# A change to a kernel

A Trainium2 kernel in Tile. Each change is traced through the code before it is run; then its result is given, and at the end why.

## The inputs

From the reference program:

~~~python
D_MODEL = 1024
BATCH = 1
SEQ = 512
DEPTH = 1
GRID_W = 64
CTX_LEN = 256
NA_HEADS = 8
NA_HEAD_DIM = 64
NA_WIN_ROWS = 8
NA_WIN_COLS = 16
GDN_HEADS = 4
GDN_HEAD_DIM = 128
GDN_CONV = 5
GDN_CHUNK = 64
D_FF = 2816
N_MOD = 9
ROPE_THETA = 10000.0
LN_EPS = 1e-6
NORM_EPS = 1e-6
DEEPNORM_ALPHA = (2 * DEPTH) ** 0.25
DEEPNORM_BETA = (8 * DEPTH) ** -0.25
NA_W = NA_HEADS * NA_HEAD_DIM
GDN_W = GDN_HEADS * GDN_HEAD_DIM
IN_SIZES = (NA_W, NA_W, NA_W, 3 * GDN_W, GDN_W, 2 * GDN_HEADS, 2 * GDN_HEADS, D_MODEL, D_MODEL)
kernel_name = 'hybrid_natten_gdn_macaron_dit_layer'
_drawn_inputs = setup_inputs
def setup_inputs(seed: int = 0) -> dict:
    key = jax.random.key(seed)
    ks = jax.random.split(key, 22)
    f32 = jnp.float32
    def nrm(k, shape, scale=1.0):
        return jax.random.normal(k, shape, f32) * scale
    n_in = sum(IN_SIZES)
    dt = jnp.exp(jax.random.uniform(ks[14], (DEPTH, 2, GDN_HEADS), f32, math.log(1e-3), math.log(1e-1)))
    return {
        'x': nrm(ks[0], (BATCH, SEQ, D_MODEL)),
        'c': nrm(ks[1], (BATCH, D_MODEL)),
        'ctx': nrm(ks[2], (BATCH, CTX_LEN, D_MODEL)),
        'c_ctx': nrm(ks[3], (D_MODEL,)),
        'w_ada': nrm(ks[4], (DEPTH, D_MODEL, N_MOD * D_MODEL), 0.5 * D_MODEL ** -0.5),
        'b_ada': nrm(ks[5], (DEPTH, N_MOD * D_MODEL), 0.02),
        'ln_g': 1.0 + nrm(ks[6], (DEPTH, 3, D_MODEL), 0.02),
        'ln_b': nrm(ks[7], (DEPTH, 3, D_MODEL), 0.02),
        'ffn1_w_in': nrm(ks[8], (DEPTH, D_MODEL, 2 * D_FF), D_MODEL ** -0.5),
        'ffn1_w_out': nrm(ks[9], (DEPTH, D_FF, D_MODEL), DEEPNORM_BETA * D_FF ** -0.5),
        'w_in': nrm(ks[10], (DEPTH, D_MODEL, n_in), D_MODEL ** -0.5),
        'na_rpb': nrm(ks[11], (DEPTH, NA_HEADS, 2 * NA_WIN_ROWS - 1, 2 * NA_WIN_COLS - 1), 0.1),
        'gdn_conv_w': nrm(ks[12], (DEPTH, GDN_CONV, 3 * GDN_W), GDN_CONV ** -0.5),
        'gdn_a_log': jnp.log(jax.random.uniform(ks[13], (DEPTH, 2, GDN_HEADS), f32, 1.0, 16.0)),
        'gdn_dt_bias': dt + jnp.log(-jnp.expm1(-dt)),
        'gdn_norm_w': 1.0 + nrm(ks[15], (DEPTH, GDN_HEAD_DIM), 0.02),
        'w_pa': nrm(ks[16], (DEPTH, NA_W, D_MODEL), NA_W ** -0.5),
        'w_pb': nrm(ks[17], (DEPTH, GDN_W, D_MODEL), GDN_W ** -0.5),
        'w_o': nrm(ks[18], (DEPTH, D_MODEL, D_MODEL), DEEPNORM_BETA * D_MODEL ** -0.5),
        'ffn2_w_in': nrm(ks[19], (DEPTH, D_MODEL, 2 * D_FF), D_MODEL ** -0.5),
        'ffn2_w_out': nrm(ks[20], (DEPTH, D_FF, D_MODEL), DEEPNORM_BETA * D_FF ** -0.5),
    }
def setup_inputs(seed=0):
    import zlib
    import numpy as np
    out = dict(_drawn_inputs(seed))
    spreads = {}
    factors = {'ctx': 5.743,
     'c_ctx': 3.452,
     'b_ada': 7.221,
     'na_rpb': 8.0,
     'gdn_a_log': 5.941,
     'gdn_dt_bias': 3.325,
     'gdn_norm_w': 8.0}
    for name, (base, spread) in spreads.items():
        noise = np.random.default_rng([zlib.crc32(name.encode()), seed]).standard_normal(out[name].shape)
        drawn = base * np.exp(spread * noise) if base else spread * noise
        out[name] = __import__('jax').numpy.asarray(drawn.astype(out[name].dtype))
    for name, factor in factors.items():
        out[name] = (out[name] * factor).astype(out[name].dtype)
    return out
~~~

## The kernel

This version passes the check below. Parts that the changes do not touch are left out, as marked.

~~~python
from contextlib import nullcontext
import math
from contextlib import ExitStack
import numpy as np
import concourse.bass as bass
import concourse.tile as tile
from concourse import mybir
F32 = mybir.dt.float32
F32R = mybir.dt.float32r
AF = mybir.ActivationFunctionType
ALU = mybir.AluOpType
AX = mybir.AxisListType.X
PSUM = bass.MemoryType.PSUM
DRAM = bass.MemoryType.DRAM
P = 128
D = 1024
KT = D // P
NX = 512
NCT = 256
NF = 22
HF = NF // 2
EPS = 1e-6
ALPHA = 2.0 ** 0.25
NEG = -1.0e30
NA_C0 = (0, 8, 24, 32)
FWD_CH = (0, 1, 2, 3, 4, 5)
BWD_CH = (1, 0, 5, 4, 3, 2)
MSTR = P * P + P
C_MF = 0
C_MB = 128
C_U = 256
C_L = 384
C_SL = 512
C_SF = 640
C_N = 768
SEC = {"qa": 0, "ka": 512, "va": 1024, "q": 1536, "k": 2048, "v": 2560, "z": 3072, "ab": 3584, "ga": 3600, "gb": 4624}
def _win_index():
    tiles, idx = [], {}
    for name, n in (("k", 4), ("v", 4), ("q", 4), ("va", 4), ("ka", 4), ("qa", 4), ("z", 4), ("ga", 8), ("gb", 8)):
        for m in range(n):
            idx[(name, m)] = len(tiles)
            tiles.append(SEC[name] + m * P)
    return tiles, idx
WIN_COLS, WIN_IDX = _win_index()
def body(ctx, tc, I, out, dbg=None):
    nc = tc.nc
    V, S, G, T = nc.vector, nc.scalar, nc.gpsimd, nc.tensor
    dbg = dbg or {}
    def pool(name, side="left", space=None):
        kw = dict(name=name, bufs=1, reuse_waits="tile")
        if space is not None:
            kw["space"] = space
        else:
            kw["side"] = side
        g = tc.tile_pool(**kw)
        st = ExitStack()
        p = st.enter_context(g)
        return p, st.close
    uid = [0]
    def tl(p, shape, tag, bufs=1, dt=F32):
        uid[0] += 1
        return p.tile(list(shape), dt, name=f"{tag}_{uid[0]}", tag=tag, bufs=bufs)
    def tt(e, o, a, b, op):
        e.tensor_tensor(o, a, b, op)
# ... lines 65 to 78 left out
    colc = tl(cp, [P, 72], "colc")
    marks = {}
    def rsqrt_eps(sp, src, n, scale=None, eng=G):
        ve = tl(sp, [P, n], f"ve{n}", 4)
        if scale is None:
            marks["ve"] = eng.tensor_scalar(ve[:], src, EPS, None, op0=ALU.add).ins
        else:
            G.tensor_scalar(ve[:], src, scale, EPS, op0=ALU.mult, op1=ALU.add)
        rs = tl(sp, [P, n], f"rs{n}", 4)
        G.tensor_tensor(rs[:], ve[:], mhalf[:, 0:n], ALU.pow)
        return rs
    def ln_stats(sp, src):
        st = tl(sp, [P, 2, 6], "bst", 4)
        V.bn_stats(st[:, 0, :], src[:, 0:512])
        V.bn_stats(st[:, 1, :], src[:, 512:1024])
        mv = tl(sp, [P, 2], "bmv", 4)
        V.bn_aggr(mv[:], st[:])
        return mv, rsqrt_eps(sp, mv[:, 1:2], 1, eng=V)
    def ln_norm(sp, dst, src, act=False, eng=V):
        mv, rs = ln_stats(sp, src)
        if act:
            nb = tl(sp, [P, 1], "nb", 4)
            marks["nb"] = V.tensor_scalar(nb[:], mv[:, 0:1], rs[:, 0:1], -1.0, op0=ALU.mult, op1=ALU.mult).ins
            marks["y"] = S.activation(dst, src[:], AF.Identity, bias=nb[:, 0:1], scale=rs[:, 0:1]).ins
        else:
            eng.tensor_scalar(dst, src[:], mv[:, 0:1], rs[:, 0:1], op0=ALU.subtract, op1=ALU.mult)
    def split(src, hi, lo, behind=()):
        with tc.issue_after(behind[0]) if behind and behind[0] else nullcontext():
            S.copy(hi, src)
        with tc.issue_after(behind[1]) if behind else nullcontext():
            marks["lo"] = V.tensor_tensor(lo, src, hi.bitcast(F32), ALU.subtract).ins
    def to_u(tp, pp, xn, uh, ul, c0, scale, shift, tag="u32", behind=()):
        u32 = tl(tp, [P, KT, P], tag)
        for hb in range(2):
# ... lines 113 to 119 left out
            ks = slice(hb * 4, hb * 4 + 4)
            split(u32[:, ks], uh[:, ks, c0:c0 + P], ul[:, ks, c0:c0 + P], behind)
        return u32
    class Stream:
        def __init__(self, wp, srcs, bufs, ahead):
            self.wp, self.srcs, self.bufs, self.ahead = wp, list(srcs), bufs, ahead
            self.q, self.i, self.extra, self.raw, self.behind = [], 0, {}, None, {}
        def fill(self, n):
            while len(self.q) < n and self.i < len(self.srcs):
                src, p, bufs, rp, rb = self.srcs[self.i], self.wp, self.bufs, self.wp, self.bufs
                if isinstance(src, tuple):
                    if src[1] not in self.extra:
                        return
                    p, bufs, rp, rb = self.extra[src[1]]
                    src = src[0]
                c = src.shape[-1]
                raw = self.raw() if self.raw else tl(rp, [P, D], "wr", rb)
                marks["raw"] = nc.sync.dma_start(raw[:, 0:c], src).ins
                hi = tl(p, [P, D], "wh", bufs, F32R)
                lo = tl(p, [P, D], "wl", bufs, F32R)
                split(raw[:, 0:c], hi[:, 0:c], lo[:, 0:c], self.behind.get(self.i, ()))
                self.q.append((hi, lo))
                self.i += 1
        def get(self, ahead=None):
            self.fill((self.ahead if ahead is None else ahead) + 1)
            return self.q.pop(0)
    def mm3(ps, wh, wl, uh, ul, nk=KT):
        for k in range(nk):
            mm3k(ps, wh, wl, uh, ul, k, nk)
    def mm3k(ps, wh, wl, uh, ul, k, nk=KT):
        a, b = wh[:, k * P:k * P + P], wl[:, k * P:k * P + P]
        T.matmul(ps, a, uh[:, k, :], start=(k == 0), stop=False)
        T.matmul(ps, a, ul[:, k, :], start=False, stop=False)
        marks["mm"] = T.matmul(ps, b, uh[:, k, :], start=False, stop=(k == nk - 1)).ins
    def down(pp, ws, hs, ntt, kl, pre=(), between=None, after=None, pieces=0, post=(), n=None):
        banks = [[tl(pp, [P, 512], "ps", 8) for _ in range(2)] for _ in range(ntt)]
        done = [0] * ntt
        def one(i, t, wh, wl, cols=((0, 0, 512), (1, 0, 512)), first=None, last=None):
            hh, hl = hs[i]
            if first is None:
                first, last = done[t] == 0, done[t] == nk - 1
                done[t] += 1
            sl = slice(t * P, (t + 1) * P)
            for j, (a, b) in enumerate(((hh, wh), (hh, wl), (hl, wh))):
                for d, c0, c1 in cols:
                    T.matmul(banks[t][d][:, c0:c1], a[:, sl], b[:, d * 512 + c0:d * 512 + c1], start=first and j == 0, stop=last and j == 2)
        nk = n or len(hs)
        n = nk - len(pre) - len(post)
# ... lines 168 to 177 left out
        if tail:
            for t in range(ntt):
                if pieces and t == ntt - 1:
                    n = 1024 // pieces
                    for c in range(0, 1024, n):
# ... lines 183 to 190 left out
    def to_row(t, pp, cols, row):
        ps = tl(pp, [8, P], "ps", 8)
        T.transpose(ps[:], cols, ident)
        S.activation(t[:], ps[:], AF.Copy, scale=0.5)
        nc.sync.dma_start(row, t[:])
    def bcast_row(dst, row):
        nc.sync.dma_start(dst[:], row.rearrange("k p -> (k p)")[None].broadcast_to([P, D]))
    def load_ln(p, i):
        g = tl(p, [P, D], "lng")
        b = tl(p, [P, D], "lnb")
        nc.sync.dma_start(g[:], I["ln_g"][i:i + 1, :].broadcast_to([P, D]))
        nc.sync.dma_start(b[:], I["ln_b"][i:i + 1, :].broadcast_to([P, D]))
        return g, b
    def post_ln(sp, t, g, b):
        mv, rs = ln_stats(sp, t)
        V.scalar_tensor_tensor(t[:], t[:], mv[:, 0:1], g[:], op0=ALU.subtract, op1=ALU.mult)
        marks["x2"] = V.scalar_tensor_tensor(t[:], t[:], rs[:, 0:1], b[:], op0=ALU.mult, op1=ALU.add).ins
    def ffn_unit(tp, pp, A, B, uh, ul, n, hh, hl):
        pa = tl(pp, [P, n], "ps", 8)
        pb = tl(pp, [P, n], "ps", 8)
        mm3(pa[:], A[0], A[1], uh, ul)
        mm3(pb[:], B[0], B[1], uh, ul)
        glu(tp, pa, pb, n, hh, hl)
    gated_by = [None]
    def glu(tp, pa, pb, n, hh, hl):
        s = tl(tp, [P, NX], "fs", 2)
        S.activation(s[:, 0:n], pa[:], AF.Silu)
        gated_by[0] = V.tensor_tensor(s[:, 0:n], s[:, 0:n], pb[:], ALU.mult).ins
        split(s[:, 0:n], hh[:, 0:n], hl[:, 0:n])
    def dot_cols(tp, raw, crow, col, c, alone=False):
        pr = raw if alone else tl(tp, [P, D], "adap")
        V.scalar_tensor_tensor(pr[:], raw[:], 1.0, crow, op0=ALU.mult, op1=ALU.mult, accum_out=col[:, c:c + 1])
    def spread_crow(pp, r, w):
        ps = [tl(pp, [P, 512], "ps", PSB[0]) for _ in range(2)]
        for d in range(2):
            T.matmul(ps[d][:], one_row[:], r[0:1, w, d * 512:(d + 1) * 512], start=True, stop=True)
        for d in range(2):
            S.activation(r[:, w, d * 512:(d + 1) * 512], ps[d][:], AF.Silu)
    def ada_gen(tps, raw_of, crow):
        for sec in range(2, 8):
            which = [(0, colx)] + ([(1, colc)] if sec < 5 else [])
            sl = slice(sec * 8, sec * 8 + 8)
            for k in range(KT):
                raw = raw_of[0]()
                nc.sync.dma_start(raw[:], I["w_adaT"][sec * KT + k])
                with tc.issue_after(marks["dot"]):
                    for w, col in which:
                        dot_cols(tps[0], raw, crow[:, w], col, sec * 8 + k, sec > 4)
# ... lines 239 to 245 left out
    def secs(col, s):
        return col[:, s * 8:s * 8 + 8]
    wp, close_wp = pool("w")
    WB = 2
# ... lines 250 to 254 left out
    CX = 384
# ... lines 256 to 269 left out
    def raw1():
        raws[0] += 1
        k = raws[0] % 5
        return tl(tp, [P, D], "wr") if k == 0 else tl(tp, [P, D], "ra", 2) if k > 2 else tl(wp, [P, D], "wr", WB)
    def rows(w, ks):
        return [w[k * P:(k + 1) * P, :] for k in ks]
    def tok_src(kind, t):
        return I["x" if kind == "x" else "ctx"][t * P:(t + 1) * P, :]
    xn = {"x": [], "c": []}
    def modulate_k(pp, kind, k):
# ... lines 280 to 291 left out
        S.activation(u32, ps[:], AF.Identity, bias=col[:, k:k + 1], scale=col[:, 8 + k:9 + k])
        split(u32, uh[:, k, c0:c0 + n], ul[:, k, c0:c0 + n])
    def order1():
        t = lambda fs: [I["up1"][2 * f + j] for f in fs for j in range(2)]
        dn = lambda a, b: rows(I["dn1"], range(a, b))
        o = t(range(F0, N1)) + t(range(N1)) + dn(0, N1) + dn(0, N1 - 2)
        return [(w, "x") if j % 3 == 1 else w for j, w in enumerate(o)]
    def h_x():
        h = tl(hxp, [P, 2, NX], "hx", N1, F32R)
        return h[:, 0], h[:, 1]
    def h_c():
        h = tl(hcp, [P, 2, NCT], "hc", N1, F32R)
        return h[:, 0], h[:, 1]
# ... lines 305 to 307 left out
    PSB = [2]
# ... lines 309 to 321 left out
    def start_f(f):
        for j in range(2):
            raw = raw0[j]
            nc.sync.dma_start(raw, I["up1"][2 * f + j])
            if 2 * f + j < 3:
                hi, lo = [(tl(wp, [P, D], n, WB, F32R) if 2 * f + j < 2 else tl(wx, [P, D], n, 1, F32R))[:] for n in ("wh", "wl")]
            else:
                hi, lo = [tl(hxp, [P, 2, NX], "hx", N1, F32R)[:].rearrange("p a n -> p (a n)") for _ in range(2)]
            split(raw, hi, lo)
            w0.append((hi, lo))
            acc0.append(tl(pp0, [P, NX], "acc", 2 * F0))
    def start_mm(i, k):
        (wh, wl), ps, sl = w0[i], acc0[i][:], slice(k * P, (k + 1) * P)
        T.matmul(ps, wh[:, sl], uxh[:, k, :], start=(k == 0), stop=False)
        T.matmul(ps, wh[:, sl], uxl[:, k, :], start=False, stop=False)
        T.matmul(ps, wl[:, sl], uxh[:, k, :], start=False, stop=(k == KT - 1))
    for k in range(KT):
# ... lines 339 to 341 left out
        for i in range(len(w0)):
            for kk in range(0 if k < F0 and i >= 2 * k else k, k + 1):
                start_mm(i, kk)
    hx, hc = [], []
# ... lines 346 to 363 left out
    def rows_out(p, tag, bufs):
        while rows_due:
            to_row(tl(p, [P, 512], tag, bufs)[0:8, 0:P], pp, *rows_due.pop(0))
    def ada_step(n=1, behind="lo"):
        marks["dot"] = marks[behind]
        for _ in range(n):
            next(ada, None)
# ... lines 371 to 377 left out
    def sums(k):
        a, b, c, d = ur[k][:, 0], ur[k][:, 1], ur[k + 4][:, 0], ur[k + 4][:, 1]
        for o, i0, i1 in ((a, b, a), (b, d, b), (d, d, a), (c, c, d)):
            V.tensor_tensor(o, i0, i1, ALU.subtract)
        split(b, uh[:, k, L1], ul[:, k, L1])
        for i, t in ((5, a), (6, d), (4, c)):
            trow[i, k] = r = row_tile(F32R)
            split(t, r[:, 0], r[:, 1])
    close_st0()
    hcp, close_hcp = pool("hc1", "right")
# ... lines 388 to 395 left out
    def t_sums(j):
        if j < 4:
            with tc.issue_after(marks["lo"]):
                sums(j)
        else:
            ada_step()
        if j == 0:
            load_g(0)
    class Seven:
        def __init__(self, f):
            self.f, self.w = f, {}
            self.ra, self.rb = tl(tp, [P, D], "ra", 2), tl(wp, [P, D], "wr", WB)
            nc.sync.dma_start(self.ra[:], I["up1"][2 * f])
            nc.sync.dma_start(self.rb[:], I["up1"][2 * f + 1])
        def keep(self, src, hi, lo, ns):
            split(src, hi, lo)
            for j, n in enumerate(ns):
                c = slice(512 * j, 512 * j + 512)
                self.w[n] = hi[:, c], lo[:, c]
        def prep_a(self):
            self.keep(self.ra[:], tl(wx, [P, D], "wh", 1, F32R)[:], tl(wx, [P, D], "wl", 1, F32R)[:], (1, 2))
        def prep_s(self):
            s, rb = sraw[0], self.rb
            V.tensor_tensor(s[:, 0:512], rb[:, 0:512], rb[:, 512:], ALU.add)
            V.tensor_tensor(s[:, 512:D], s[:, 0:512], self.ra[:, 0:512], ALU.subtract)
            self.keep(s[:, 0:D], tl(wp, [P, D], "wh", WB, F32R)[:], tl(wp, [P, D], "wl", WB, F32R)[:], (5, 6))
        def prep_3(self):
            s = sraw[0]
            V.tensor_tensor(s[:, D:], self.ra[:, 512:], s[:, 512:D], ALU.subtract)
            self.keep(s[:, D:], tl(tp, [P, 512], "fs", 2, F32R)[:], tl(tp, [P, 512], "fs", 2, F32R)[:], (3,))
        def prep_b(self):
            ra, rb = self.ra, self.rb
            V.tensor_tensor(rb[:, 0:512], ra[:, 0:512], rb[:, 0:512], ALU.subtract)
            self.keep(rb[:], tl(wp, [P, D], "wh", WB, F32R)[:], tl(wp, [P, D], "wl", WB, F32R)[:], (7, 4))
        def product(self, i):
            ps = tl(pp, [P, CX], "ps", 8)
            wh, wl = self.w[i]
            for k, (mh, ml) in enumerate(moved[i]):
                a, b = wh[:, k * P:(k + 1) * P], wl[:, k * P:(k + 1) * P]
                T.matmul(ps[:], a, mh, start=k == 0, stop=False)
                T.matmul(ps[:], a, ml, start=False, stop=False)
                T.matmul(ps[:], b, mh, start=False, stop=k == 3)
            return ps[:]
        def run(self, r):
# ... lines 440 to 459 left out
            V.tensor_tensor(c21, c21, self.product(4), ALU.add)
            marks["h"] = V.tensor_tensor(c1[:], c1[:], c2[:], ALU.mult).ins
            nc.gpsimd.dma_start(hd[self.f - N1].rearrange("p (a n) -> p a n", a=2), c1[:])
            if r:
# ... lines 464 to 466 left out
    def load_g(w):
        g[:] = [tl(tp, [P, 512], "fs", 2) for _ in range(2)]
        row = gates[(w, 2)].rearrange("k p -> (k p)")[None]
        for d in range(2):
            nc.sync.dma_start(g[d][:], row[:, d * 512:(d + 1) * 512].broadcast_to([P, 512]))
# ... lines 472 to 490 left out
    NHX = 9
# ... lines 492 to 498 left out
    def raw2():
        raws2[0] += 1
        return tl(tp, [P, D], "wr") if raws2[0] % 2 else tl(sgp, [P, D], "wr")
# ... lines 502 to 519 left out
    def evac1(p, banks, acc, out, g):
        out_sum, nm = tl(p, [P, 2], "os", 6), tl(p, [P, 1], "nm", 6)
        for d in range(2):
            sl = slice(d * 512, (d + 1) * 512)
            h = tl(p, [P, 512], "h1", 2)
            V.tensor_tensor(h[:], banks[d][:], g[:, sl], ALU.mult)
            V.scalar_tensor_tensor(out[:, sl], h[:], 1.0, acc[:, sl], op0=ALU.mult, op1=ALU.add, accum_out=out_sum[:, d:d + 1])
        V.tensor_scalar(nm[:], out_sum[:, 0:1], out_sum[:, 1:2], -1.0 / D, op0=ALU.add, op1=ALU.mult)
        return nm
    def spread(p, src, nm):
        sq = tl(p, [P, D], "sq")
        ss = tl(p, [P, 1], "ss", 4)
        S.activation(sq[:], src[:], AF.Square, bias=nm[:, 0:1], accum_out=ss[:, 0:1])
        return rsqrt_eps(p, ss[:, 0:1], 1, 1.0 / D)
# ... lines 534 to 550 left out
    def u2(p, pp, kind, t, y):
        uh, ul, col = (uxh, uxl, colx) if kind == "x" else (uch, ucl, colc)
        to_u(p, pp, y, uh, ul, t * P, secs(col, 4), secs(col, 3))
    wp2, close_wp2 = pool("w1b")
    NT = 4
# ... lines 556 to 561 left out
    def h_load(t, src):
        nc.sync.dma_start(t[:, 1].bitcast(F32), src)
        split(t[:, 1].bitcast(F32), t[:, 0], t[:, 1])
        return t[:, 0], t[:, 1]
    def h_split(n):
        while len(hx) < min(n, N2):
            hx.append(h_load(tl(hxp, [P, 2, NX], "hx", NHX, F32R), hd[len(hx), :, 0:NX]))
    def h_split_c(n):
        while len(hc) < min(n, N2):
            hc.append(h_load(tl(hcp, [P, 2, NCT], "hc", N2, F32R), hd[len(hc), :, NX:]))
    def h_next(j):
        h_split(j + 7)
        h_split_c(2 * j + 2)
        if j > 3:
            with tc.issue_after(marks["raw"]):
                nc.sync.dma_start(accx[j - 4][:], accd[j - 4])
        ada_step(ADA3[j])
# ... lines 579 to 603 left out
    def between(j):
        if j in FIN1:
            t = FIN1.index(j)
            u2(fc, pp, "x", t, finish1(fc, "x", t, accx[t], nms[t]))
    def after(t, j, banks):
        if j == NT - 1:
            nms.append(evac1(lp, banks, x1c[t], x1c[t], gc))
# ... lines 611 to 615 left out
    FILLS = [(n, 0) for n in ("qa", "ka", "va")] + [(n, m) for m in range(8) for n in ("ga", "gb")]
# ... lines 617 to 619 left out
    src = [I["wab"] if n == "ab" else I["w" + n][m] if n in ("pa", "pb") else I["win"][WIN_IDX[(n, m)]] for n, m in order]
    ws2 = Stream(wp, [(w, "a") if j < 24 and j % 3 == 2 else w for j, w in enumerate(src)], WB, 2)
    ws2.fill(2)
    close_wp2()
# ... lines 624 to 638 left out
    def win_w(name, m):
        assert next(names) == (name, m)
        return ws.get()
    def win_x(w, halves=1):
        px = tl(pm, [P, NX], *PMB)
        n = NX // halves
        for i in range(halves):
            mm3(px[:, i * n:(i + 1) * n], w[0], w[1], uxh[:, :, i * n:(i + 1) * n], uxl[:, :, i * n:(i + 1) * n])
        return px
    def win_c(w):
        pc = tl(pm, [P, NCT], *PMB)
        mm3(pc[:], w[0], w[1], uch, ucl)
        return pc
    def fill_spill(p, name, m, dst, parts=1):
        w = win_w(name, m)
        px = tl(pm, [P, NX], *PMB)
        for k in range(KT):
            if k and k % (KT // parts) == 0:
                yield
            mm3k(px[:], w[0], w[1], uxh, uxl, k)
# ... lines 659 to 697 left out
    NR = 3
# ... lines 699 to 761 left out
    def conv(px, pc, j):
        C = tl(ga_, [P, 772], "convc", 2)
        R = convr[cvn[0] % NR]
# ... lines 765 to 774 left out
    def to_tok(C, lo, n):
        ps = tl(pg, [P, n, P], "pg", 5)
        for t in range(n):
            T.transpose(ps[:, t, :], C[:, lo + t * P:lo + (t + 1) * P], ident)
        return ps
    def l2n(ps, dst, n):
        sq = tl(ga_, [P, 4, P], "sq", 2)
        S.activation(sq[:, 0:n], ps[:], AF.Square)
        ss = tl(ga_, [P, 4], "ss", 2)
        V.tensor_reduce(ss[:, 0:n], sq[:, 0:n], AX, ALU.add)
        rs = rsqrt_eps(ga_, ss[:, 0:n], n)
        V.tensor_tensor(dst, ps[:], rs[:, :, None].to_broadcast([P, n, P]), ALU.mult)
    def rot(kn, dst):
        t1 = tl(ga_, [P, 4, P], "t1")
        t2 = tl(ga_, [P, 4, P], "t2")
        V.tensor_tensor(t1[:], kn[:], rope[:, 0], ALU.mult)
        kv = kn[:].rearrange("p t (a h f) -> p (t a) h f", a=2, h=2)
        sv = rope[:, 1].rearrange("p t (a h f) -> p (t a) h f", a=2, h=2)
        tv = t2[:].rearrange("p t (a h f) -> p (t a) h f", a=2, h=2)
        V.tensor_tensor(tv[:, :, 0], kv[:, :, 1], sv[:, :, 0], ALU.mult)
        V.tensor_tensor(tv[:, :, 1], kv[:, :, 0], sv[:, :, 1], ALU.mult)
        G.tensor_tensor(dst, t1[:], t2[:], ALU.add)
    def unit_k(h):
        w = win_w("k", h)
        C = conv(win_x(w), win_c(w), 4 + h)
# ... lines 800 to 812 left out
    def unit_v(h):
        w = win_w("v", h)
        C = conv(win_x(w), win_c(w), 8 + h)
        yield
        for c0, lo, n in ((0, 0, 2), (2, 260, 4)):
            ps = to_tok(C, lo, n)
            S.copy(vtok[h][:, c0:c0 + n], ps[:])
    def unit_q(h):
        C = conv(win_x(win_w("q", h)), None, h)
        yield
        ps = to_tok(C, 260, 4)
        kn = tl(ga_, [P, 4, P], "kn", 2)
        l2n(ps, kn[:], 4)
        rot(kn, kn[:])
        yield
        ps = tl(pg, [P, 4, P], "pg", 5)
        for t in range(4):
            T.transpose(ps[:, t, :], kn[:, t, :], ident)
        S.activation(qT[h][:], ps[:], AF.Copy, scale=128.0 ** -0.5)
    def unit_kc(m):
        pc = win_c(win_w("ka", m))
        c = tl(ga_, [P, NCT], "vsc", 2)
        S.copy(c[:], pc[:])
        nc.sync.dma_start(kcd[m], c[:])
        yield
    def unit_vc(m):
        pc = win_c(win_w("va", m))
        c = tl(ga_, [P, NCT], "vsc", 2)
        S.copy(c[:], pc[:])
        yield
        ps = tl(pg, [P, 2, P], "pg", 5)
        for q in range(2):
            T.transpose(ps[:, q, :], c[:, q * P:(q + 1) * P], ident)
        t = tl(ga_, [P, 2, P], "vcs")
        V.tensor_copy(t[:], ps[:])
        nc.sync.dma_start(vcd[m], t[:])
# ... lines 849 to 858 left out
    next(units[0])
    with tc.issue_after(marks["mm"]):
        T.matmul(tl(pp, [P, 512], "ps", 8)[:, 0:64], uxh[:, 0, 0:P], uxh[:, 0, 0:64], start=True, stop=True)
    u2(fc, pp, "c", 1, ys[1])
# ... lines 863 to 884 left out
    RATE = {"g": (2, 3.0, 0.7), "l": (7.2,), "i": (1.5, 0, 0), "s": (0.7, 0.9, 0.5)}
    NBT, NAT, NT6, NTT = 8, 8, 1, 2
    last = [None]
    def mm(*a, **k):
        last[0] = T.matmul(*a, **k).ins
    def mt(*a):
        last[0] = T.transpose(*a).ins
    def fill_steps():
        dst = {"qa": qad, "ka": kad, "va": vad, "ga": gad, "gb": gbd}
        for n, m in FILLS:
            for _ in fill_spill(spool[0], n, m, dst[n], FS):
                done[0] += 1
                yield
    fills, due = fill_steps(), [0.0]
    def turn(kind, i):
        due[0] += RATE[kind][i]
        while due[0] >= 1:
            due[0] -= 1
            with tc.issue_after(last[0]):
                next(fills, None)
    def mats_of(s):
        return [(0, FWD_CH[s], 0), (0, FWD_CH[s], 1), (1, BWD_CH[s], 0), (1, BWD_CH[s], 1)]
# ... lines 907 to 933 left out
    def decay_place(s, p):
        if s == 2 or s < 2 and p == 1:
            a = 2 * (s == 2)
            return oaccs[p if s == 2 else s][:, a:a + 2].rearrange("p a b c -> p (a b) c")
        return tl(gb_, [P, 4, P], "Dt", 2)[:]
    def gram(p, s, bd, g):
# ... lines 940 to 942 left out
        for m, (d, c, i) in enumerate(mats):
            msk = cst[:, (C_MF if d == 0 else C_MB):][:, 0:P]
            with tc.issue_after(marks["At" if s > 3 else "Bt"]) if s > 1 else nullcontext():
                V.scalar_tensor_tensor(Dt[:, m], Dt[:, m], gcum[:, d, s, 2 * p + i:2 * p + i + 1], msk, op0=ALU.subtract, op1=ALU.add)
        S.activation(Dt[:], Dt[:], AF.Exp)
        Bt, At = tl(gq, [P, 4, P], "Bt", NBT), None
        for n, t in enumerate(products(p, s)):
            if n == 0:
                for m, (d, c, i) in enumerate(mats):
                    b = V.scalar_tensor_tensor(Bt[:, m], t[m] if s == 1 else t[:, m], beta[:, d, s, 2 * p + i:2 * p + i + 1], Dt[:, m], op0=ALU.mult, op1=ALU.mult)
                if s < 2:
                    marks["Bt"] = b.ins
                nc.sync.dma_start(bass.AP(bd.tensor, bd.offset + g * MSTR, [[P, P], [4 * MSTR, 4], [1, P]]), Bt[:])
            else:
                At = tl(gq, [P, 4, P], "At", NAT)
                a = V.tensor_tensor(At[:], t[:], Dt[:], ALU.mult)
                if s < 4:
                    marks["At"] = a.ins
        return Bt, At
    def base_inverse(bd, rd):
        L = tl(gb_, [P, 32, 32], "L")
# ... lines 964 to 988 left out
    def inverse(bi, st, rd, Bts):
# ... lines 990 to 1006 left out
        py = tl(pgq, [P, 4, 32], "pi", 2)
# ... lines 1008 to 1012 left out
        Y = tl(gq, [P, 4, 32], "Y2", 2)
# ... lines 1014 to 1032 left out
        py = tl(pgq, [P, 4, 64], "pi", 2)
# ... lines 1034 to 1049 left out
    def bc4(t, s, p):
        return t[:, :, s, 2 * p:2 * p + 2, None].to_broadcast([P, 2, 2, P])
    def v4(t):
        return t.rearrange("p (d i) c -> p d i c", d=2)
# ... lines 1054 to 1077 left out
            kt = tl(gq, [P, 4, P], "ktail")
            for m, (d, c, i) in enumerate(mats):
                S.activation(kt[:, m], ktok[2 * p + i][:, c], AF.Copy, scale=etg[:, d, s, 2 * p + i:2 * p + i + 1])
            ps = tl(pgq, [P, 4, P], "pc", 2)
            for m in range(4):
                mm(ps[:, m, :], kt[:, m], vn[:, m], start=True, stop=True)
            turn("s", s // 2)
            Sn = tl(gq, [P, 4, P], f"S{p}", 2)
            if Sst is None:
                V.tensor_copy(Sn[:], ps[:])
            else:
                for m, (d, c, i) in enumerate(mats):
                    V.scalar_tensor_tensor(Sn[:, m], Sst[:, m], egt[:, d, s, 2 * p + i:2 * p + i + 1], ps[:, m], op0=ALU.mult, op1=ALU.add)
        if s >= 2:
            o1 = tl(pgq, [P, 4, P], "pc", 2)
            for m, (d, c, i) in enumerate(mats):
                mm(o1[:, m, :], qT[2 * p + i][:, c - 2], Sst[:, m], start=True, stop=True)
            turn("s", s // 2)
            ot = tl(gq, [P, 4, P], "otmp")
            V.tensor_tensor(v4(ot[:]), v4(o1[:]), bc4(eg, s, p), ALU.mult)
            o2 = tl(pgq, [P, 4, P], "pc", 2)
            for m in range(4):
                mm(o2[:, m, :], At[:, m], vn[:, m], start=True, stop=True)
            turn("s", s // 2)
            if s < 4:
                V.tensor_tensor(oacc[:, cf - 2], ot[:, 0:2], o2[:, 0:2], ALU.add)
                V.tensor_tensor(oacc[:, cb - 2], ot[:, 2:4], o2[:, 2:4], ALU.add)
            else:
                V.tensor_tensor(ot[:], ot[:], o2[:], ALU.add)
                G.tensor_tensor(oacc[:, cf - 2], oacc[:, cf - 2], ot[:, 0:2], ALU.add)
                G.tensor_tensor(oacc[:, cb - 2], oacc[:, cb - 2], ot[:, 2:4], ALU.add)
        return Sn
    def gdn_out(p):
        oacc = oaccs[p]
        for t2 in range(2):
            o = oacc[:, 2 * t2:2 * t2 + 2].rearrange("p t i c -> p (t i) c")
            sq = tl(gq, [P, 4, P], "r", 2)
            S.activation(sq[:], o, AF.Square)
            ss = tl(gq, [P, 4], "ss", 2)
            V.tensor_reduce(ss[:], sq[:], AX, ALU.add)
            rs = rsqrt_eps(gq, ss[:], 4, 1.0 / 128.0)
            V.tensor_tensor(o, o, rs[:, :, None].to_broadcast([P, 4, P]), ALU.mult)
        for i in range(2):
            ps = tl(pgq, [P, 4, P], "pc", 2)
            for t in range(4):
                mt(ps[:, t, :], oacc[:, t, i, :], ident)
            o = tl(gq, [P, 4, P], "vn", 2)[:].rearrange("p t c -> p (t c)")
            S.activation(o, ps[:].rearrange("p t c -> p (t c)"), AF.Copy, scale=nw[:, 0:1])
            nc.sync.dma_start(obd[2 * p + i], o)
    Sst = [None, None]
    res, rds, inv = {}, {}, {}
    def grams(bi):
        bd = tl(dp, [16 * MSTR], f"bd{bi}")[:]
        rds[bi] = tl(dp, [64, 1024], f"rd{bi}")[:]
        for j in (0, 2, 1, 3) if bi == 0 else range(4):
            res[(bi, j)] = gram(j % 2, 2 * bi + j // 2, bd, 2 * (j % 2) + j // 2)
        return base_inverse(bd, rds[bi])
    def step(gen, n=8):
        for _ in range(n):
            next(gen, None)
    def inv_of(bi, st):
        inv[(bi, 2 * st)], inv[(bi, 2 * st + 1)] = inverse(bi, st, rds[bi], [res[(bi, 2 * st + p)][0] for p in range(2)])
    def scan_of(bi, j):
        p = j % 2
        Sst[p] = scan_step(p, 2 * bi + j // 2, inv[(bi, j)], res[(bi, j)][1], Sst[p])
    for _ in range(N0 * FS):
        next(fills)
    step(grams(0))
    base = grams(1)
    turn("l", 0)
    inv_of(0, 0)
    step(base, 4)
    inv_of(0, 1)
    step(base)
    scan_of(0, 0)
    scan_of(0, 1)
    base = grams(2)
    scan_of(0, 2)
    step(base, 2)
    scan_of(0, 3)
    step(base, 2)
    inv_of(1, 0)
    step(base, 2)
    scan_of(1, 0)
    step(base)
    close_gb()
    ne, close_ne = pool("ne", "right")
    def att_load(p, m, behind=(None, None)):
        qk = []
        for n, c, src in (("qa", NX, qad), ("ka", NX, kad), ("kc", NCT, kcd)):
            hi, lo = tl(p, [P, c], n + "h", 1, F32R), tl(p, [P, c], n, 1, F32R)
            nc.sync.dma_start(lo[:].bitcast(F32), src[m])
            with tc.issue_after(behind[0]) if behind[0] else nullcontext():
                S.copy(hi[:], lo[:].bitcast(F32))
            G.tensor_tensor(lo[:], lo[:].bitcast(F32), hi[:].bitcast(F32), ALU.subtract)
            qk.append((hi[:], lo[:]))
        bias = tl(p, [P, 3, 2, 256], "bias")
        nc.sync.dma_start(bias[:], I["na_bias"][:, :, 2 * m:2 * m + 2, :].rearrange("t p h k -> p t h k"))
        va = tl(p, [P, NX], "va")
        nc.sync.dma_start(va[:], vad[m])
        w = tl(p, [P, 4, 8, 32], "vst")
        pv = va[:].rearrange("p (r c) -> p r c", c=64)
        with tc.issue_after(behind[1]) if behind[1] else nullcontext():
            for b in range(4):
                S.copy(w[:, b], pv[:, :, NA_C0[b]:NA_C0[b] + 32])
        return *qk, bias, w
    ready = att_load(ne, 0)
    scan_of(1, 1)
    inv_of(1, 1)
    inv_of(2, 0)
    scan_of(1, 2)
    scan_of(1, 3)
    inv_of(2, 1)
    for j in range(4):
        scan_of(2, j)
    for p in range(2):
        gdn_out(p)
    if "ob" in dbg:
        nc.sync.dma_start(dbg["ob"].rearrange("p m t -> m p t"), obd)
    while done[0] < (len(FILLS) - NLATE) * FS or done[0] % FS:
        next(fills)
    close_gq()
    close_gd()
    close_pgq()
    close_pm()
    pm, close_pm = pool("pmc", space=PSUM)
    pg, close_pg = pool("pgc", space=PSUM)
    PMB[:] = "pm", 1
    np_, close_npj = pool("nproj")
    oah = tl(np_, [P, 4, NX], "oah", 1, F32R)
    oal = tl(np_, [P, 4, NX], "oal", 1, F32R)
    obh = tl(np_, [P, 4, NX], "obh", 1, F32R)
    obl = tl(np_, [P, 4, NX], "obl", 1, F32R)
    yb = tl(np_, [P, KT, NX], "yb")
    na_, close_na = pool("na")
    def att_values(w):
        wf = w[:].rearrange("p b r c -> p b (r c)")
        vw = tl(na_, [P, 4, 2, P], "vw", 2)
        for hb in range(2):
            ps = tl(pg, [P, 4, P], "pt", 2)
            for q in range(4):
                b, kt = hb * 2 + q // 2, q % 2
                T.transpose(ps[:, q, :], wf[:, b, kt * P:(kt + 1) * P], ident)
            V.tensor_copy(vw[:, hb * 2:hb * 2 + 2].rearrange("p b k c -> p (b k) c"), ps[:])
        return vw
    def attend(m, qa, ka, kc, bias, w, between):
        vc = tl(na_, [P, 2, P], "vc", 2)
        nc.sync.dma_start(vc[:], vcd[m])
        po = tl(pg, [P, 4, P], "po", 1)
        dg = [tl(na_, [P, NX], "z", 2)[:].rearrange("p (b i c) -> p b i c", b=2, i=2) for _ in range(2)]
        for b in range(4):
            pts = []
            sc = tl(pg, [P, 2, 512], "sc", 2)
            for o, k in ((0, [t.rearrange("p (r c) -> p r c", c=64)[:, :, NA_C0[b]:NA_C0[b] + 32] for t in ka]), (256, kc)):
                for j, (u, v) in enumerate(((0, 0), (0, 1), (1, 0))):
                    for i in range(2):
                        r = slice(i * 64, i * 64 + 64)
                        last = T.matmul(sc[:, i, o:o + 256], qa[u][r, b * P:(b + 1) * P], k[v][r], start=j == 0, stop=j == 2, tile_position=(i * 64, 0))
            between(m, b, last.ins)
            V.tensor_tensor(sc[:, :, 0:256], sc[:, :, 0:256], bias[:, (0, 1, 1, 2)[b]], ALU.add)
            nm = tl(na_, [P, 2], "nm", 4)
            V.tensor_reduce(nm[:], sc[:], AX, ALU.max, negate=True)
            pr = tl(na_, [P, 2, 512], "pr", 2)
            sm = tl(na_, [P, 2], "sm", 4)
            for i in range(2):
                S.activation(pr[:, i], sc[:, i], AF.Exp, bias=nm[:, i:i + 1], accum_out=sm[:, i:i + 1])
            marks["rec"] = V.reciprocal(sm[:], sm[:]).ins
            for i in range(2):
                G.tensor_scalar(dg[b // 2][:, b % 2, i], ident, sm[:, i:i + 1], None, op0=ALU.mult)
            for i in range(2):
                pt = tl(pg, [P, 4, P], "pt", 2)
                for q in range(4):
                    T.transpose(pt[:, q, :], pr[:, i, q * P:(q + 1) * P], ident)
                pT = tl(na_, [P, 4, P], "pT", 4)
                marks["pT", b] = S.copy(pT[:], pt[:]).ins
                pts.append(pT)
            if b == 0:
                vw = att_values(w)
            if m == 0:
                ob_part(b)
            for q in range(4):
                for i, pT in enumerate(pts):
                    f = slice(i * 64, i * 64 + 64)
                    vv = vw[:, b, q, f] if q < 2 else vc[:, q - 2, f]
                    T.matmul(po[f, b, :], vv, pT[:, q, :], start=(q == 0), stop=(q == 3), tile_position=(0, i * 64))
        ri = tl(pg, [P, 4, P], "pt", 2)
        for b in range(4):
            for i in range(2):
                T.matmul(ri[i * 64:i * 64 + 64, b, :], ones[:], dg[b // 2][:, b % 2, i], start=True, stop=True, tile_position=(0, i * 64))
        rv = tl(na_, [P, NX], "ob", 2)[:].rearrange("p (b c) -> p b c", b=4)
        S.copy(rv, ri[:])
        oa = tl(na_, [P, NX], "oa", 2)
        rc = lambda t: t.rearrange("p b (r c) -> p r b c", c=16)
        V.tensor_tensor(oa[:].rearrange("p (r b c) -> p r b c", b=4, c=16), rc(po[:]), rc(rv), ALU.mult)
        if "oa" in dbg:
            nc.sync.dma_start(dbg["oa"][:, m], oa[:])
        split(oa[:], oah[:, m], oal[:, m])
    def ob_load(m):
        nc.sync.dma_start(yb[:, m], obd[m])
        nc.sync.dma_start(yb[:, 4 + m], zd[m])
    def ob_split(m, b):
        split(yb[:, m], obh[:, m], obl[:, m], (marks["pT", b], marks["rec"]))
    def ob_part(b):
        if b:
            ob_split(b - 1, b)
        with tc.issue_after(marks["rec"]):
            V.scalar_tensor_tensor(yb[:, b], yb[:, 4 + b], 0.5, yb[:, b], op0=ALU.mult, op1=ALU.mult)
        if b == 3:
            ob_split(3, 3)
    spool[0] = na_
    def gated(name, gd, m, oh, ol):
        wh, wl = win_w(name, m)
        gt = tl(np_, [P, NX], "gt", 2)
        nc.sync.dma_start(gt[:], gd[m])
        ps = tl(pm, [P, NX], *PMB)
        mm3(ps[:], wh, wl, oh, ol, 4)
        return gt, ps
    pbs = iter(range(8))
    SLOTS = ((1, 0), (1, 1), (1, 3), (2, 1), (2, 3), (3, 0), (3, 2), (3, 3))
    def between(m, b, scores):
        if m == 0:
            ob_load(b)
        if m == 3:
            wso.fill(b + 1)
        if (m, b) in SLOTS:
            with tc.issue_after(scores):
                j = next(pbs)
                gt, ps = gated("pb", gbd, j, obh, obl)
                V.scalar_tensor_tensor(yb[:, j], gt[:], 1.0, ps[:], op0=ALU.add, op1=ALU.mult)
    for m in range(4):
        if m == 3:
            close_ne()
            close_ux()
            h2a, close_h2a = pool("h2a", "right")
            wb, close_wb = pool("w3", "right")
            wso = Stream(wp, [(w, k) if k else w for w, k in zip(rows(I["w_o"], range(KT)), ("b", "b", "b", "b", "o", "o", "o", ""))], WB, 1)
            wso.extra = {"b": (wb, 4, np_, 2)}
        attend(m, *ready, between)
        if m == 0:
            for _ in fills:
                pass
        if m < 3:
            ready = att_load((na_, ne)[m % 2], m + 1, (marks["pT", 1], marks["pT", 2]) if m == 0 else (None, None))
    close_na()
    close_pg()
    close_pm()
    pm, close_pm = pool("pmd", space=PSUM)
    PMB[:] = "pm", 4
    NH = 4
    yp, close_yp = pool("yp", "right")
    yh = tl(yp, [P, KT, NX], "yh", 1, F32R)
    yl = tl(yp, [P, KT, NX], "yl", 1, F32R)
    wo, close_wo = pool("wo", "right")
    wso.extra["o"] = (wo, 3, np_, 2)
    for m in range(8):
        wso.fill(min(4 + (m + 1) // 2, 7))
        gt, ps = gated("pa", gad, m, oah, oal)
        V.scalar_tensor_tensor(gt[:], gt[:], 1.0, ps[:], op0=ALU.add, op1=ALU.mult)
        G.tensor_tensor(yb[:, m], yb[:, m], gt[:], ALU.add)
        split(yb[:, m], yh[:, m], yl[:, m])
    close_npj()
    close_pm()
    pp, close_pp = pool("pp3", space=PSUM)
    x2d = tl(dp, [4, P, D], "x2d")
    up, close_up = pool("u3")
    tl(up, [P, 16], "gap")
    uxh = tl(up, [P, KT, NX], "uxh", 1, F32R)
    uxl = tl(up, [P, KT, NX], "uxl", 1, F32R)
    tl(up, [P, 48], "gap2")
    lp, close_lp = pool("l3")
    gx = tl(lp, [P, D], "gx")
    bcast_row(gx, gates[(0, 5)])
    lng, lnb = load_ln(lp, 1)
    def finish2(t, banks):
        x2 = tl(lp, [P, D], "xr", 2)
        nc.gpsimd.dma_start(x2[:], x1d[t])
        for d in range(2):
            sl = slice(d * 512, (d + 1) * 512)
            h = tl(lp, [P, 512], "h1")
            V.tensor_tensor(h[:], banks[d][:], gx[:, sl], ALU.mult)
            V.scalar_tensor_tensor(x2[:, sl], x2[:, sl], ALPHA, h[:], op0=ALU.mult, op1=ALU.add)
        post_ln(lp, x2, lng, lnb)
        if "x2" in dbg:
            nc.sync.dma_start(dbg["x2"][t * P:(t + 1) * P, :], x2[:])
        y = tl(lp, [P, D], "y1", 2)
        ln_norm(lp, y[:], x2, act=True)
        nc.scalar.dma_start(x2d[t], x2[:])
        return y
    u32s = {}
    def u3(t, y):
        u32s[t] = to_u(lp if t < 3 else lp2, pp, y, uxh, uxl, t * P, secs(colx, 7), secs(colx, 6),
                       behind=(None, norms[3]["ve"]) if t == 2 else ())
    def u3_sums():
        lo, hi = slice(0, 4), slice(4, 8)
        us = []
        for t in (2, 3):
            sl = slice((t - 2) * P, (t - 1) * P)
            a, b = tl(lp, [P, D], "y1", 2)[:].rearrange("p (k c) -> p k c", k=KT), u32s[t]
            V.tensor_tensor(a, uxh[:, :, sl].bitcast(F32), uxl[:, :, sl].bitcast(F32), ALU.add)
            for o, i0, i1 in ((a[:, lo], b[:, lo], a[:, lo]), (b[:, lo], b[:, hi], b[:, lo]), (b[:, hi], b[:, hi], a[:, lo]), (a[:, hi], a[:, hi], b[:, hi])):
                V.tensor_tensor(o, i0, i1, ALU.subtract)
            us.append((sl, a, b))
        for sl, a, b in us:
            for src, (h, l) in ((a, t14), (b[:], t32)):
                split(src, h[:, :, sl], l[:, :, sl])
    ys, norms = [], []
    def after(t, j, banks):
        if j == KT - 1:
            ys.append(finish2(t, banks))
            norms.append(dict(marks))
        if t > 1 and j == JU:
            u3(t - 2, ys[t - 2])
    JU, FU = 2, (1, 3)
    down(pp, wso, [(yh[:, k], yl[:, k]) for k in range(KT)], 4, KT, after=after)
    close_wo()
    close_yp()
    up2, close_up2 = pool("t3", "right")
    tl(up2, [P, 16], "gap")
    t14 = [tl(up2, [P, KT, NX // 2], n, 1, F32R) for n in ("t14h", "t14l")]
    t32 = [tl(up2, [P, KT, NX // 2], n, 1, F32R) for n in ("t32h", "t32l")]
    tl(up2, [P, 48], "gap2")
    wc, close_wc = pool("w4", "right")
    lp2, close_lp2 = pool("l3b")
    hs = []
    key = lambda j: "" if j in (0, 5) else "b" if j < 5 else "c"
    src = [I["up2"][i] for i in range(2 * NH)]
    ws = Stream(wp, [(w, key(j)) if key(j) else w for j, w in enumerate(src)], WB, 2)
    ws.extra = {"b": (wb, 4, wp, WB), "c": (wc, 2, wp, WB)}
    ws.behind = {j: (norms[t]["y"], norms[u][m]) for j, t, u, m in ((2, 1, 2, "nb"), (3, 1, 2, "nb"), (4, 2, 3, "x2"), (5, 2, 3, "x2"), (6, 2, 3, "nb"), (7, 2, 3, "nb"))}
    def h2(p, n):
        hs.append((tl(p, [P, NX], "hh", n, F32R), tl(p, [P, NX], "hl", n, F32R)))
        return hs[-1]
    w0 = []
    hh0 = [h2(h2a, NH) for _ in range(NH)]
    for i in range(2):
        sl = slice(256 * i, 256 * i + 256)
        for f, h in enumerate(hh0):
            if i == 0:
                w0.append((ws.get(), ws.get(2 * NH - 2 - 2 * f)))
                if f in FU:
                    u3(2 + FU.index(f), ys[2 + FU.index(f)])
            ffn_unit(lp, pp, *w0[f], uxh[:, :, sl], uxl[:, :, sl], 256, h[0][:, sl], h[1][:, sl])
            if i and f == 0:
                with tc.issue_after(gated_by[0]):
                    u3_sums()
    close_wc()
    close_lp2()
    close_lp()
    tp, close_tp = pool("t2")
    sw, close_sw = pool("sw")
    def blocks(f):
        ra, rb = tl(wp, [P, D], "wr", WB), tl(sw, [P, D], "rb", 2)
        nc.sync.dma_start(rb[:], I["up2"][2 * f + 1])
        nc.sync.dma_start(ra[:], I["up2"][2 * f])
        a11, a12, a21, a22 = ra[:, 0:512], ra[:, 512:1024], rb[:, 0:512], rb[:, 512:1024]
        s, sl, sh = [tl(sw, [P, 3, 512], n, b, d) for n, b, d in (("s", 1, F32), ("sl", 2, F32R), ("sh", 2, F32R))]
        V.tensor_tensor(s[:, 0], a21, a22, ALU.add)
        V.tensor_tensor(s[:, 1], s[:, 0], a11, ALU.subtract)
        G.tensor_tensor(a21, a11, a21, ALU.subtract)
        V.tensor_tensor(s[:, 2], a12, s[:, 1], ALU.subtract)
        ah, al = tl(wp, [P, D], "wh", WB, F32R), tl(wp, [P, D], "wl", WB, F32R)
        bh, bl = tl(sw, [P, D], "bh", 2, F32R), tl(sw, [P, D], "bl", 2, F32R)
        split(ra[:], ah[:], al[:])
        split(s[:, 0], sh[:, 0], sl[:, 0])
        split(s[:, 1:], sh[:, 1:], sl[:, 1:])
        split(rb[:], bh[:], bl[:])
        S_ = lambda j: (sh[:, j], sl[:, j])
        H_ = lambda h, l, j: (h[:, 512 * j:512 * j + 512], l[:, 512 * j:512 * j + 512])
        return {1: H_(ah, al, 0), 2: H_(ah, al, 1), 3: S_(2), 4: H_(bh, bl, 1), 5: S_(0), 6: S_(1), 7: H_(bh, bl, 0)}
    half = lambda hl, k0, c0: [t[:, k0:k0 + 4, c0:c0 + 256] for t in hl]
    moved = {1: half((uxh, uxl), 0, 0), 2: half((uxh, uxl), 4, 0), 3: half((uxh, uxl), 4, 256),
             4: half(t14, 4, 0), 5: half(t14, 0, 0), 6: half(t32, 4, 0), 7: half(t32, 0, 0)}
    def product(w, i, ps):
        (wh, wl), (uh, ul) = w[i], moved[i]
        for k in range(4):
            a, b = wh[:, k * P:(k + 1) * P], wl[:, k * P:(k + 1) * P]
            T.matmul(ps[:], a, uh[:, k], start=k == 0, stop=False)
            T.matmul(ps[:], a, ul[:, k], start=False, stop=False)
            T.matmul(ps[:], b, uh[:, k], start=False, stop=k == 3)
    hc = [tl(h2a, [P, NX], "hr", 2)[:] for _ in range(2)]
    def seven(w):
        sn = tl(tp, [P, 4, 256], "sn", 2)
        def made(i):
            ps = tl(pp, [P, 256], "ps", 8)
            product(w, i, ps)
            return ps[:]
        c11, c12, c21, c22 = [sn[:, j] for j in range(4)]
        p = made(1)
        S.copy(c11, p)
        p2, p5 = made(2), made(5)
        S.copy(c22, p5)
        V.tensor_tensor(c21, c11, made(6), ALU.add)
        V.tensor_tensor(c11, c11, p2, ALU.add)
        V.tensor_tensor(c12, c21, c22, ALU.add)
        V.tensor_tensor(c12, c12, made(3), ALU.add)
        V.tensor_tensor(c21, c21, made(7), ALU.add)
        G.tensor_tensor(c22, c21, c22, ALU.add)
        S.activation(sn[:, 0:2], sn[:, 0:2], AF.Silu)
        V.tensor_tensor(c21, c21, made(4), ALU.add)
        V.tensor_tensor(whole().rearrange("p (a n) -> p a n", a=2), sn[:, 0:2], sn[:, 2:4], ALU.mult)
    def whole():
        if not hc:
            c = tl(wb, [P, D], "wh" if len(hs) // 2 % 2 else "wl", 4)
            hc.extend((c[:, 0:NX], c[:, NX:]))
        hs.append(hc.pop(0))
        return hs[-1]
    def plain(f):
        w = []
        for j, (rp, rn, p, n) in enumerate(((wp, "wr", wp, ("wh", "wl")), (sw, "rb", sw, ("bh", "bl")))):
            raw = tl(rp, [P, D], rn, 2)
            nc.sync.dma_start(raw[:], I["up2"][2 * f + j])
            w.append([tl(p, [P, D], x, 2, F32R) for x in n])
            split(raw[:], *[x[:] for x in w[-1]])
        return w
    def eight(w):
        pa, pb = tl(pp, [P, NX], "ps", 8), tl(pp, [P, NX], "ps", 8)
        mm3(pa[:], *w[0], uxh, uxl)
        mm3(pb[:], *w[1], uxh, uxl)
        s = tl(tp, [P, 2 * NX], "sn", 2)
        S.activation(s[:, 0:NX], pa[:], AF.Silu)
        V.tensor_tensor(whole(), s[:, 0:NX], pb[:], ALU.mult)
    take = lambda f: (eight, plain(f)) if (f - NH) % 6 == 5 else (seven, blocks(f))
    ready = [take(NH), take(NH + 1)]
    for f in range(NH, NF):
        do, w = ready.pop(0)
        do(w)
        if f + 2 < NF:
            ready.append(take(f + 2))
    close_sw()
    close_tp()
    close_up2()
    close_up()
    wd, close_wd = pool("w5")
    hd, close_hd = pool("h3")
    lp, close_lp = pool("l4")
    gx = tl(lp, [P, D], "gx")
    lng, lnb = load_ln(lp, 2)
    arow = tl(lp, [P, D], "arow")
    ws = Stream(wp, [(w, "d") if j % 6 > 1 else w for j, w in enumerate(rows(I["dn2"], range(NF)))], WB, 2)
    ws.extra = {"d": (wd, 4, wp, WB)}
    raw = hs[NH:]
    hs[NH:] = []
    def between(j):
        for h in raw[2 * j:2 * j + 2]:
            split(h, *[t[:] for t in h2(hd, 13)])
        if j == 4:
            nc.sync.dma_start(arow[:], sild.broadcast_to([P, D]))
        if 4 < j < 13:
            c = 59 + j
            raw8 = tl(lp, [P, D], "x2", 2)
            with tc.issue_after(marks["raw"]):
                nc.sync.dma_start(raw8[:], I["w_adaT"][c])
            dot_cols(lp, raw8, arow[:], colx, c, True)
        if j == 13:
            V.tensor_tensor(colx[:, 64:72], colx[:, 64:72], bcol[:, 64:72], ALU.add)
            V.tensor_scalar(colx[:, 64:72], colx[:, 64:72], 0.5, None, op0=ALU.mult)
            nc.gpsimd.dma_start(gates[(0, 8)].rearrange("k p -> p k"), colx[:, 64:72])
            nc.gpsimd.dma_start(gx[:], gates[(0, 8)].rearrange("k p -> (k p)")[None].broadcast_to([P, D]))
    PIECES = 2
# ... lines 1537 to 1568 left out
def _consts():
    i = np.arange(P)
    c = np.zeros((P, C_N), np.float32)
    c[:, C_U:C_U + P] = i[:, None] <= i[None, :]
    c[:, C_L:C_L + P] = i[:, None] >= i[None, :]
    c[:, C_MF:C_MF + P] = np.where(i[:, None] <= i[None, :], 0.0, NEG)
    c[:, C_MB:C_MB + P] = np.where(i[:, None] >= i[None, :], 0.0, NEG)
    c[P - 1, C_SL:C_SL + P] = 1.0
    c[0, C_SF:C_SF + P] = 1.0
    return c
def _rope():
    f = (10000.0 ** (-np.arange(32, dtype=np.float32) / np.float32(32))).astype(np.float32)
    t = np.arange(NX)
    pos = np.stack([t // 64, t % 64], -1).astype(np.float32)
    ang = (pos[:, :, None] * f).astype(np.float32)
    cos, sin = np.cos(ang), np.sin(ang)
    C = np.stack([cos, cos], 2).reshape(NX, P)
    Sg = np.stack([-sin, sin], 2).reshape(NX, P)
    r = np.stack([C, Sg]).astype(np.float32)
    return np.ascontiguousarray(r.reshape(2, 4, P, P).transpose(2, 0, 1, 3))
def _mtiles(w):
    K, N = w.shape
    return w.reshape(K // P, P, N // P, P).transpose(2, 1, 0, 3).reshape(N // P, P, K)
def _na_bias(rpb):
    h = rpb.shape[0]
    o = np.full((3, P, h, 8, 32), np.float32(NEG), np.float32)
    rq, cq = np.arange(P) // 16, np.arange(P) % 16
    for ty, b in enumerate((0, 1, 3)):
        w = 16 * b + cq
        st = np.clip(w - 8, 0, 48)
        for p in range(P):
            js = np.arange(st[p], st[p] + 16)
            o[ty, p][:, :, js - NA_C0[b]] = rpb[:, 7 - rq[p]:15 - rq[p], :][:, :, js - w[p] + 15]
    return o.reshape(3, P, h, 256)
# ... lines 1603 to 1635 left out
def kernel(**inputs):
# ... lines 1637 to 1640 left out
    for name, a in layout(inputs).items():
        arrays[f"in_{name}_dram"] = a
        I[name] = nc.dram_tensor(f"in_{name}_dram", a.shape, mybir.dt.from_np(a.dtype), kind="ExternalInput").ap()
    out = nc.dram_tensor("out_0_dram", (NX, D), F32, kind="ExternalOutput").ap()
    with tile.TileContext(nc, schedule_with_timeline_sim=True) as tc:
        with ExitStack() as ctx:
            body(ctx, tc, I, out)
    r = _run(nc, [arrays], core_ids=[0])
    return r.results[0]["out_0_dram"].reshape(1, NX, D)
~~~

## The check

Each version is built for the chip and then run in the instruction-level simulator with its race detector on. The run must end, and the outputs must be finite and agree with the reference within bounds. A version can fail by a data race, a semaphore race, a deadlock, NaN or inf, wrong values, a read of memory that it has not written, or a refusal by the build. The simulator fills memory that was never written with NaN and refuses most reads of bytes that still belong to an earlier tile. Tile gives a tile its slot at its first write; tiles of one tag take their slots in the order in which the code first writes them, while other ready work may be reordered; a deadlock over slots is found when the kernel is built. The race detector takes semaphore waits and drains, with what follows from them, as order. Queue order serves between TensorE's matmuls and transposes, except in the row-tile case below; on another engine it does not order a compute instruction's write after an earlier compute instruction's read, whatever the distance. It also counts as data races, when nothing orders them, two engines on one PSUM bank and 32-partition quadrant, reads included; two matmuls from different row tiles of one tiling mode into one bank and quadrant; and two Pool instructions in which different Q7 cores both read or both write the same 16 partitions, the cores being counted from each operand's start partition. A wait on an engine's compute instruction covers its earlier compute instructions. Most reads of SBUF or PSUM bytes last written under another tensor's name are refused, padding included.

## Change 1, to the kernel above

~~~diff
--- before.py
+++ after.py
@@ -1275,15 +1275,14 @@
     def ob_load(m):
         nc.sync.dma_start(yb[:, m], obd[m])
         nc.sync.dma_start(yb[:, 4 + m], zd[m])
-    def ob_split(m, b):
-        split(yb[:, m], obh[:, m], obl[:, m], (marks["pT", b], marks["rec"]))
     def ob_part(b):
-        if b:
-            ob_split(b - 1, b)
-        with tc.issue_after(marks["rec"]):
-            V.scalar_tensor_tensor(yb[:, b], yb[:, 4 + b], 0.5, yb[:, b], op0=ALU.mult, op1=ALU.mult)
-        if b == 3:
-            ob_split(3, 3)
+        for m in (2 * b - 2, 2 * b - 1):
+            if 0 <= m < 4:
+                split(yb[:, m], obh[:, m], obl[:, m], (marks["pT", b], marks["rec"]))
+        for m in (2 * b, 2 * b + 1):
+            if m < 4:
+                with tc.issue_after(marks["rec"]):
+                    V.scalar_tensor_tensor(yb[:, m], yb[:, 4 + m], 0.5, yb[:, m], op0=ALU.mult, op1=ALU.mult)
     spool[0] = na_
     def gated(name, gd, m, oh, ol):
         wh, wl = win_w(name, m)
@@ -1317,7 +1316,7 @@
             for _ in fills:
                 pass
         if m < 3:
-            ready = att_load((na_, ne)[m % 2], m + 1, (marks["pT", 1], marks["pT", 2]) if m == 0 else (None, None))
+            ready = att_load((na_, ne)[m % 2], m + 1, (marks["pT", 1] if m == 0 else None, marks["pT", 2 - m] if m < 2 else None))
     close_na()
     close_pg()
     close_pm()
~~~

### Trace

1. The hunks in the diff's order.
 - `ob_split` is removed. It split one column block `yb[:, m]` into `obh[:, m]` and `obl[:, m]`, behind `marks["pT", b]` and `marks["rec"]`.
 - `ob_part(b)` is rewritten. It used to gate block b and split block b-1 (plus block 3 at b = 3). It now splits blocks 2b-2 and 2b-1, then gates blocks 2b and 2b+1, each only where the index is in 0..3. It touches `yb[:, 0:8]`, `obh` and `obl`, all in pool "nproj". No PSUM bank, shape or tag changes.
 - The `att_load` call: for m = 0 the pair stays `(marks["pT", 1], marks["pT", 2])`. For m = 1 it becomes `(None, marks["pT", 1])`. For m = 2 it stays `(None, None)`.

2. Index coverage of the new `ob_part`, run by hand over b = 0..3.
 - b = 0: split range (-2, -1), nothing; gate blocks 0 and 1.
 - b = 1: split blocks 0 and 1; gate blocks 2 and 3.
 - b = 2: split blocks 2 and 3; gate range (4, 5), nothing.
 - b = 3: split range (4, 5), nothing; gate range (6, 7), nothing.
 Each block is gated once and split once, with the gate traced before the split. As a count the coverage is complete, so no block of `obh` or `obl` is left without a writer.

3. Question: has each gated block arrived by the time it is gated? The gate reads `yb[:, 4 + m]` and `yb[:, m]`. Their producer is `ob_load(m)`, with `nc.sync.dma_start(yb[:, m], obd[m])` and `nc.sync.dma_start(yb[:, 4 + m], zd[m])`. Its only printed caller is `between`, in `if m == 0: ob_load(b)`. The diff leaves both unchanged.

4. The order inside `attend(0, ...)` for one b is this. The score matmuls are traced, then `between(m, b, last.ins)`, which loads block b only. Softmax, reciprocal, the `dg` scaling, transposes and `pT` copies follow. Then come `att_values` at b = 0 and `ob_part(b)`.
 - Trip b = 0: `ob_load(0)` writes `yb[:, 0]` and `yb[:, 4]`. Then `ob_part(0)` gates m = 0, reading `yb[:, 4]` and `yb[:, 0]`, both written. It next gates m = 1, reading `yb[:, 5]` and `yb[:, 1]`. Those are written by `ob_load(1)`, which is first traced in trip b = 1, later in the program.
 Nothing has written blocks 1 and 5 of this `yb` before that read.

5. Could an earlier write to `yb` have supplied them? `yb = tl(np_, [P, KT, NX], "yb")` is created after `close_gq()`, `close_gd()` and the PSUM closes, in the new pool "nproj". Between that line and the first `attend`, the printed lines only define functions and set `spool[0] = na_`. The other writers are the `V.scalar_tensor_tensor(yb[:, j], ...)` in `between`, whose first SLOTS entry is (1, 0), and the `G.tensor_tensor(yb[:, m], ...)` after all four attends. Both come later. The remaining fills write through `spool[0]` and DRAM targets, not `yb`. No earlier writer exists.

6. Could the scheduler move the later DMA in front of the read? The dependency tracking follows program order. `ob_load(1)` writes bytes that the earlier-traced gate reads and writes, so it becomes a write after a read and is held behind the gate. The ordering machinery therefore enforces the wrong order. `tc.issue_after(marks["rec"])` only adds a no-sync edge to an earlier Vector instruction and brings no data.

7. Is the tile at least placed, so that this is a memory read and not a slot problem? `yb` receives its slot at its first write, `ob_load(0)`, and the whole tile of 8 x 512 fp32 (16 KiB per partition) is placed there. The gate on block 1 reads 2 KiB per partition at offset 2 KiB and 2 KiB at offset 10 KiB. Those bytes either belong to a tile of a closed pool or were never written. Either state meets the same class of failure at this instruction.

8. Trip b = 1. `ob_load(1)` refills `yb[:, 1]` with the ungated `obd[1]`, overwriting the gate's result. `ob_part(1)` then splits blocks 0 and 1, so block 1 goes into `obh` and `obl` ungated, which would be a wrong value by itself. It also gates blocks 2 and 3, reading 2, 6, 3 and 7, none loaded: `ob_load(2)` is in trip 2 and `ob_load(3)` in trip 3.

9. Trip b = 2. `ob_load(2)` overwrites block 2, and then blocks 2 and 3 are split. Block 3 at that point holds only the gate's output from unwritten inputs. Trip b = 3 loads block 3, and nothing consumes it before the branch product at slot j = 3 rewrites it. These follow from the same cause and come later.

10. Engine rules and marks of the new instructions. The splits use `S.copy` and `V.tensor_tensor` on SBUF operands as before, and the gate is the same Vector instruction on full 128-partition blocks, so the quadrants match. `marks["pT", b]` is set in the same trip before `ob_part(b)`, and `marks["rec"]` as well. The split loop at b = 0 is empty, so no mark is missing. Two gates in a row write disjoint blocks. All legal.

11. Consumers of `obh` and `obl`. `gated("pb", gbd, j, obh, obl)` first runs at (1, 0), after all four trips of m = 0. All blocks are split by trip 2, so these reads come after their writers. Closed by `SLOTS` starting at (1, 0).

12. The `att_load` hunk. At m = 1, `marks["pT", 2 - m]` is `marks["pT", 1]`, set in `attend(1, ...)`, already traced. The block holds only the four `S.copy(w[:, b], ...)`, and the mark is a ScalarE copy on the same queue, so the edge points backwards in the program. Could it close a slot cycle? At m = 1 the load goes to `ne`, whose single "vst" slot was last read by `att_values` in `attend(0)`. Nothing in `attend(1)` up to that mark waits for the new `w`. The edge only delays the copies. At m = 2 the guard `m < 2` yields `None`. This hunk closes clean.

13. Weighing. The `att_load` hunk and the mark uses hold. The gate of block 1 in `ob_part(0)` reads `yb[:, 1]` and `yb[:, 5]` before `ob_load(1)` exists in program order, on every schedule. The wrong values of steps 8 and 9 come later, and NaN would arise only from that same read of unwritten memory. The forecast is a refused read of unwritten or stale SBUF bytes at that first early gate.

Verdict before the run: it reads memory that it has not written, or goes out of bounds (chance of passing: 2 in 100).

### Result

The version read memory that it had not written, or went out of bounds.

~~~text
RuntimeError: Attempt to read data for sbuf tensor yb_1758_9566 (id: 1352) accessed memory that's potentially conflicting with
  - qT_978_5227 (line 62, 
~~~

## Trying a fix

Step 4 found it: in trip 0, `ob_part(0)` gates block 1 before `ob_load(1)`. The refused read is of `yb_1758_9566` (id 1352), whose bytes still belong to `qT_978_5227`; the message is cut at line 62. Loads must lead gates, two blocks per trip.

~~~diff
--- before.py
+++ after.py
@@ -1273,7 +1273,9 @@
             nc.sync.dma_start(dbg["oa"][:, m], oa[:])
         split(oa[:], oah[:, m], oal[:, m])
-    def ob_load(m):
-        nc.sync.dma_start(yb[:, m], obd[m])
-        nc.sync.dma_start(yb[:, 4 + m], zd[m])
+    def ob_load(b):
+        for m in (2 * b, 2 * b + 1):
+            if m < 4:
+                nc.sync.dma_start(yb[:, m], obd[m])
+                nc.sync.dma_start(yb[:, 4 + m], zd[m])
     def ob_part(b):
         for m in (2 * b - 2, 2 * b - 1):
~~~

Trip 0 loads blocks 0, 1, 4 and 5 before gating 0 and 1; trip 1 loads 2, 3, 6 and 7 before gating 2 and 3. Each block is loaded, gated and split once, so no later load overwrites a gate. Space is unchanged, and both `gdn_out` calls precede the loads. The remaining risk is that earlier loads and the new marks steer the scheduler into a different order and expose a slot deadlock or Pool race; that seems small. Chance of passing: 88 in 100.

The patched version passed the check.

The run confirms that the early gates were the fault and that loading both blocks first cures it; the patched version was not run on a chip. The patch writes no wait of its own; Tile now makes each gate wait for the loads traced before it. It keeps the whole change, and gives up only the loading of one block per trip: two blocks now arrive in the trip that gates them. The `att_load` hunk was not tested alone.

## Why change 1 failed

The check's own rule decides: most reads of bytes last written under another tensor's name are refused, and the gate's read is one of them. In the kernel before the change, `ob_part(b)` gated only block b, which `ob_load(b)` had just loaded.

A chip would be harmed too (not run). The gate would use stale bytes, and the later load would replace its result: blocks 1 and 2 would be split ungated, block 3 from garbage.

The trace in hindsight. The forecast was right, by the right cause; step 4 decided it. Step 5 has a slip that changes nothing: the printed lines before the first `attend` do not "only define functions and set `spool[0] = na_`". They also open pool "na" and create `pbs` and `SLOTS`; none of these writes `yb`. Step 7's 16 KiB tile and its offsets of 2 KiB and 10 KiB hold. The result settles step 7's either-or: the bytes conflict with an earlier tile. The wrong values in steps 8 and 9 were not run. No deciding step rested on left-out lines.

To carry over. When a per-trip consumer is regrouped to handle two blocks per trip, list for each trip the blocks its loads have already been traced for. A loader that still brings one block per trip, with no lead over the consumer, leaves the second block unwritten at its first read and later overwrites the result.
